# A change to a kernel

A Trainium2 kernel in Tile. Each change is traced through the code before it is run; then its result is given, and at the end why.

## The inputs

From the reference program:

~~~python
D_MODEL = 1024
BATCH = 1
SEQ = 512
DEPTH = 1
D_RNN = 512
RNN_BLOCKS = 8
RNN_BLOCK_DIM = D_RNN // RNN_BLOCKS
CONV_WIDTH = 4
LRU_C = 8.0
N_HEADS = 8
N_KV = 2
HPG = N_HEADS // N_KV
HEAD_DIM = 64
D_ATTN = N_HEADS * HEAD_DIM
D_MIX = D_RNN + D_ATTN
KV_W = N_KV * HEAD_DIM
CMP_LEN = 32
CMP_STRIDE = 16
CMP_HIDDEN = 256
SLC_BLK = 64
SLC_TOPN = 16
WIN = 512
WIN_Q_BLK = 128
SLC_Q_BLK = 64
FORCE_SCORE = 1.0e4
ROPE_THETA = 500000.0
ROPE_DIM = HEAD_DIM // 4
D_FF = -(-8 * D_MODEL // (3 * 256)) * 256
EPS = 1e-6
IN_SIZES = (D_RNN, D_RNN, D_ATTN, KV_W, KV_W, KV_W, KV_W, KV_W, KV_W, 3 * N_HEADS)
D_IN = sum(IN_SIZES)
SPLIT_POINTS = tuple(int(v) for v in np.cumsum(IN_SIZES)[:-1])
kernel_name = "hymba_rglru_nsa_hybrid"
~~~

The reference program's inputs, by name, type and shape:

~~~text
x: float32 [1, 512, 1024]
positions: int32 [1, 512]
attn_norm_w: float32 [1, 1024]
w_in: float32 [1, 1024, 2328]
conv_w: float32 [1, 4, 512]
conv_b: float32 [1, 512]
gate_a_w: float32 [1, 8, 64, 64]
gate_a_b: float32 [1, 512]
gate_x_w: float32 [1, 8, 64, 64]
gate_x_b: float32 [1, 512]
lru_lambda: float32 [1, 512]
q_norm_w: float32 [1, 64]
k_norm_w: float32 [1, 64]
cmp_pos: float32 [1, 32, 64]
cmp_k_w1: float32 [1, 2048, 256]
cmp_k_w2: float32 [1, 256, 64]
cmp_v_w1: float32 [1, 2048, 256]
cmp_v_w2: float32 [1, 256, 64]
rnn_out_norm_w: float32 [1, 512]
attn_out_norm_w: float32 [1, 512]
w_out: float32 [1, 1024, 1024]
ffn_norm_w: float32 [1, 1024]
w_gate: float32 [1, 1024, 2816]
w_up: float32 [1, 1024, 2816]
w_down: float32 [1, 2816, 1024]
~~~

## The kernel

This version passes the check below. Parts that the changes do not touch are left out, as marked.

~~~python
import math
from contextlib import ExitStack
import numpy as np
import concourse.bass as bass
import concourse.tile as tile
from concourse import mybir
from concourse._compat import with_exitstack
from concourse.masks import make_identity
F32 = mybir.dt.float32
F32R = mybir.dt.float32r
BF16 = mybir.dt.bfloat16
I32 = mybir.dt.int32
AF = mybir.ActivationFunctionType
ALU = mybir.AluOpType
AX = mybir.AxisListType
PSUM = bass.MemoryType.PSUM
P = 128
T = 512
D = 1024
DF = 2816
NT = T // P
KC = D // P
HD = 64
NCMP = 31
CST = 16
CLEN = 32
HID = 256
EPS = 1e-6
NEG = -1.0e30
INV_FREQ = [float(v) for v in np.power(np.float64(500000.0), -np.arange(8) * 2.0 / 16.0).astype(np.float32)]
GELU_C0 = math.sqrt(2.0 / math.pi)
GELU_C1 = GELU_C0 * 0.044715
TWO_PI = 2.0 * math.pi
R_ANW, R_CW, R_CB, R_GA, R_GX, R_LAM, R_RW, R_AW, R_POS = 0, 8, 24, 28, 32, 36, 40, 44, 48
N_ROWS = 64
def _split(v, bits):
    m, e = math.frexp(v)
    return math.ldexp(round(m * (1 << bits)), e - bits)
@with_exitstack
def hybrid_layer(ctx, tc, x, pos, pack, w_in, gate_a, gate_x, qnw, knw, ck1, ck2, cv1, cv2, w_out, fnw, w_gate, w_up, w_down, out):
    nc = tc.nc
    V, S, G, PE = nc.vector, nc.scalar, nc.gpsimd, nc.tensor
    cst = ctx.enter_context(tc.tile_pool(name="cst", bufs=1))
    per = ctx.enter_context(tc.tile_pool(name="per", bufs=1))
    qkp = ctx.enter_context(tc.tile_pool(name="qkp", bufs=1))
    pad = ctx.enter_context(tc.tile_pool(name="pad", bufs=1))
    wst = ctx.enter_context(tc.tile_pool(name="wst", bufs=5))
    dram = ctx.enter_context(tc.tile_pool(name="dram", bufs=1, space=bass.MemoryType.DRAM))
    big = ctx.enter_context(tc.tile_pool(name="big", bufs=1))
    sml = ctx.enter_context(tc.tile_pool(name="sml", bufs=4))
    psp = ctx.enter_context(tc.tile_pool(name="psp", bufs=1, space=PSUM))
    cnt = [0]
    def nm(s):
        cnt[0] += 1
        return f"{s}_{cnt[0]}"
    TILES = (3, 2, 1, 0)
    RAWS = 4
    SLOTS = {"qk": 16, "yr": 8, "rt": 8, "y": 4, "tr": 6}
    def bank(s, n):
        return psp.tile([P, 512], F32, tag=f"bank{n}", name=nm(s))
    rota = {}
    def rot(s, banks):
        rota[s] = rota.get(s, -1) + 1
        return bank(s, banks[rota[s] % len(banks)])
    def b2(s, dt=F32, tag="tr"):
        return (qkp if tag == "qk" else big).tile([P, 512], dt, tag=tag, name=nm(s), bufs=SLOTS[tag])
    def small(shape, s, dt=F32, bufs=None):
        return sml.tile(shape, dt, tag=s, name=nm(s), **({} if bufs is None else {"bufs": bufs}))
    def f(ap):
        return ap.bitcast(F32)
    def after(ins, *prev):
        for p in prev:
            tc.add_manual_dep(ins.ins, p.ins.name, mybir.DependencyInfo(mybir.DependencyClass.NoSync, mybir.DependencyReason.DATA), reason="order")
        return ins
    def mm(o, l, r, start, stop, **kw):
        PE.matmul(o, lhsT=l, rhs=r, start=start, stop=stop, **kw)
    def mm3(o, l, r, start, stop, **kw):
        mm(o, l[0], r[0], start, False, **kw)
        mm(o, l[0], r[1], False, False, **kw)
        mm(o, l[1], r[0], False, stop, **kw)
    def tp(o, i, n=P):
        PE.transpose(o, i, ident[:n, :n])
    def lo_of(o, full, hi):
        V.tensor_tensor(out=o, in0=full, in1=f(hi), op=ALU.subtract)
    last = [None]
    def load(out, in_, pinned=False):
        ins = nc.sync.dma_start(out=out, in_=in_)
        if pinned and last[0] is not None:
            after(ins, last[0])
        last[0] = ins
    def weights_in(src, tag):
        raw = wst.tile([P, 4, 256], F32, tag="raw", bufs=RAWS, name=nm("raw"))
        load(raw, src)
        out_ = []
        for u in range(2):
            hi, lo = (b2(n, F32R, tag=tag) for n in ("wxh", "wxl"))
            rv = raw[:, 2 * u : 2 * u + 2].rearrange("p a b -> p (a b)")
            S.copy(hi, rv)
            lo_of(lo, rv, hi)
            out_ += [(hi[:, a * 256 : (a + 1) * 256], lo[:, a * 256 : (a + 1) * 256]) for a in range(2)]
        return out_
    def weights(src, a, b, lo_eng=None, row=None, halves=False):
        raw = wst.tile([P, 1024], F32, tag="raw", bufs=RAWS, name=nm("raw"))
        rv = raw[:, : a * b].rearrange("p (a b) -> p a b", a=a)
        load(rv, src)
        hi = wst.tile([P, 1024], F32R, tag="whi", name=nm("whi"))
        lo = wst.tile([P, 1024], F32R, tag="wlo", name=nm("wlo"))
        n = a * b
        if row is not None:
            for i in range(a):
                cs = slice(i * b, (i + 1) * b)
                S.activation(hi[:, cs], raw[:, cs], AF.Copy, scale=col(row + i))
                V.scalar_tensor_tensor(out=lo[:, cs], in0=raw[:, cs], scalar=col(row + i), in1=f(hi[:, cs]), op0=ALU.mult, op1=ALU.subtract)
        else:
            for c in (slice(0, n // 2), slice(n // 2, n)) if halves else (slice(0, n),):
                S.copy(hi[:, c], raw[:, c])
                if lo_eng is G:
                    S.activation(lo[:, c], raw[:, c], AF.Copy, scale=-1.0)
                    G.dma_start(out=lo[:, c], in_=raw[:, c].bitcast(F32R), accum_op=ALU.add)
                else:
                    (lo_eng or V).tensor_tensor(out=lo[:, c], in0=raw[:, c], in1=f(hi[:, c]), op=ALU.subtract)
        return [tuple(t[:, : a * b].rearrange("p (a b) -> p a b", a=a)[:, i] for t in (hi, lo)) for i in range(a)]
    def x_tile(s):
        return wst.tile([P, 1024], F32, tag="x", name=nm(s), bufs=NT)
    cst.tile([P, 240], F32, name="pad_c")
    pad.tile([P, 16], F32, name="pad_k")
    x_sb = [x_tile("x_sb") for _ in range(NT)]
    x2_dram = dram.tile([T, D], F32, name="x2")
    pk = cst.tile([P, 544], F32, tag="misc", name="pk", bufs=3)[:N_ROWS, :P]
    nc.scalar.dma_start(out=pk, in_=pack)
    pi = cst.tile([8, P], I32, name="pi")
    G.memset(pi, 0)
    def load_x(t):
        load(x_sb[t], x[t * P : (t + 1) * P])
    load_x(0)
    load_x(1)
    ident = cst.tile([P, P], F32, name="ident")
    make_identity(nc, ident)
    ident_b = cst.tile([P, P], BF16, name="ident_b")
    V.tensor_copy(ident_b, ident)
    ones = cst.tile([P, P], F32, name="ones")
    V.memset(ones, 1.0)
    nhalf = cst.tile([P, 16], F32, name="nhalf")
    V.memset(nhalf, -0.5)
    mask_t = cst.tile([P, P], BF16, name="mask_t")
    G.memset(mask_t, 0.0)
    G.affine_select(out=mask_t, in_=mask_t, pattern=[[1, P]], compare_op=ALU.is_ge, fill=NEG, base=0, channel_multiplier=-1)
    blk = cst.tile([4, 4, P], BF16, name="blk")
    G.memset(blk, 1.0)
    G.affine_select(out=blk, in_=blk, pattern=[[-1, 4], [0, P]], compare_op=ALU.is_equal, fill=0.0, base=0, channel_multiplier=1)
    mask_d = cst.tile([P, P], BF16, name="mask_d")
    G.memset(mask_d, 0.0)
    G.affine_select(out=mask_d, in_=mask_d, pattern=[[-1, P]], compare_op=ALU.is_ge, fill=NEG, base=0, channel_multiplier=1)
    mask_x = cst.tile([P, 56], BF16, name="mask_x")
# ... lines 155 to 158 left out
    par = cst.tile([P, N_ROWS], F32, name="par")
    V.tensor_copy(par, ptp[:, :N_ROWS])
    def col(r):
        return par[:, r : r + 1]
    def rsqrt(dst, src, n, w):
        ms = small([P, 16], "ms")[: src.shape[0], :w]
        V.tensor_scalar(ms, src, 1.0 / n, EPS, ALU.mult, ALU.add)
        G.tensor_tensor(out=dst, in0=ms, in1=nhalf[: src.shape[0], :w], op=ALU.pow)
    ar = per.tile([P, 2, 2, KC, T // 2], F32R, name="ar")
    def hT(k, a0, a1):
        if a1 - a0 == T:
            return ar[:, :, 0, k], ar[:, :, 1, k]
        u, o = divmod(a0, T // 2)
        return ar[:, u, 0, k, o : o + a1 - a0], ar[:, u, 1, k, o : o + a1 - a0]
    def wide(ap, n):
        return ap.rearrange("p (u t) -> p u t", u=2) if n == T else ap
    ssx = cst.tile([P, NT], F32, name="ssx")
    rstd = cst.tile([P, NT], F32, name="rstd")
    pins = {}
    def x_half(hf):
        for k in range(0, KC, 2):
            pt = rot("xT", (4, 5, 6, 7))
            for c in range(2):
                for t in range(2):
                    tp(pt[:, (2 * c + t) * P : (2 * c + t + 1) * P], x_sb[2 * hf + t][:, (k + c) * P : (k + c + 1) * P])
            for c in range(2):
                src = pt[:, c * 256 : (c + 1) * 256]
                hi, lo = hT(k + c, hf * 256, (hf + 1) * 256)
                pins["x"] = S.activation(hi, src, AF.Copy, scale=col(R_ANW + k + c))
                V.scalar_tensor_tensor(out=lo, in0=src, scalar=col(R_ANW + k + c), in1=f(hi), op0=ALU.mult, op1=ALU.subtract)
    def x_stats():
        for t in range(NT):
            jk = b2("jk", tag="qk")
            jk2 = b2("jk", tag="qk")
            ss2 = small([P, 2], "ss2")
            after(S.activation(jk, x_sb[t][:, :512], AF.Square, accum_out=ss2[:, 0:1]), pins["x"])
            after(S.activation(jk2, x_sb[t][:, 512:], AF.Square, accum_out=ss2[:, 1:2]), pins["x"])
            V.tensor_tensor(out=ssx[:, t : t + 1], in0=ss2[:, 0:1], in1=ss2[:, 1:2], op=ALU.add)
        rsqrt(rstd, ssx, D, NT)
    def w_in_piece(kk, c0, n):
        return weights(w_in[kk * 256 : (kk + 1) * 256, c0 : c0 + n].rearrange("(a p) n -> p a n", p=P), 2, n, V if c0 in (0, 2048) else G, halves=c0 == 0 and kk == 0)
    def proj_cm(c0, banks):
        acc = [bank("pcm", banks[i]) for i in range(4)]
        def step(w, k, a0, a1):
            for m in range(4):
                l = tuple(p[:, m * P : (m + 1) * P] for p in w)
                mm3(wide(acc[m][:, a0:a1], a1 - a0), l, hT(k, a0, a1), k == 0 and a0 == 0, k == KC - 1 and a1 == T)
        if c0 == 0:
            x_half(0)
# ... lines 208 to 213 left out
            for k in range(4):
                step(ws[k], k, 256, 512)
        for kk in range(2 if c0 == 0 else 0, 4):
            ws = w_in_piece(kk, c0, 512)
            for a in range(2):
                step(ws[a], 2 * kk + a, 0, 256)
                step(ws[a], 2 * kk + a, 256, T)
        return acc
    rbc = cst.tile([P, 544], F32, tag="misc", name="rbc", bufs=3)[:, :T]
    xr_ps = proj_cm(0, (0, 1, 2, 3))
    x_stats()
    dgs = []
    for t in range(NT):
        dg = b2("dg", tag="qk")[:, :P]
        V.tensor_scalar(dg, ident, rstd[:, t : t + 1], None, ALU.mult)
        dgs.append(dg)
    prb = bank("prb", 4)
    for t in range(NT):
        mm(prb[:, t * P : (t + 1) * P], ones, dgs[t], True, True)
    S.copy(rbc, prb)
    load(pi[0:4, :], pos.rearrange("(t p) -> t p", p=P), True)
    cpv = pos.rearrange("(c s) -> s c", s=CST)[CST - 1 : CST, 1:]
    for g in range(2):
        load(pi[4:5, g * CLEN : g * CLEN + NCMP], cpv, True)
    pf = cst.tile([P, 544], F32, tag="misc", name="pf", bufs=3)[:8, :P]
    V.tensor_copy(pf, pi)
    ppf = bank("ppf", 5)
    tp(ppf[:, :8], pf, 8)
    posf = cst.tile([P, 8], F32, name="posf")
    V.tensor_copy(posf, ppf[:, :8])
    ifr = cst.tile([P, 8], F32, name="ifr")
    for i, v in enumerate(INV_FREQ):
        V.memset(ifr[:, i : i + 1], v)
    ang = cst.tile([P, 5, 8], F32, name="ang")
    V.tensor_tensor(out=ang, in0=posf[:, 0:5].unsqueeze(2).to_broadcast([P, 5, 8]), in1=ifr.unsqueeze(1).to_broadcast([P, 5, 8]), op=ALU.mult)
# ... lines 249 to 251 left out
    MAGIC = 12582912.0
    cos16 = cst.tile([P, 5, 2, 8], F32, name="cos16")
    sin16 = cst.tile([P, 5, 2, 8], F32, name="sin16")
    for quarter, dst in ((0.25, cos16), (0.0, sin16)):
# ... lines 256 to 258 left out
        V.tensor_scalar(kq, kq, MAGIC, None, ALU.add)
        V.tensor_scalar(kq, kq, MAGIC, None, ALU.subtract)
        V.scalar_tensor_tensor(out=rd, in0=kq, scalar=-c1, in1=ang, op0=ALU.mult, op1=ALU.add)
        V.scalar_tensor_tensor(out=rd, in0=kq, scalar=-c2, in1=rd, op0=ALU.mult, op1=ALU.add)
        V.scalar_tensor_tensor(out=rd, in0=kq, scalar=-c3, in1=rd, op0=ALU.mult, op1=ALU.add)
# ... lines 264 to 269 left out
    sp2 = cst.tile([P, 4], F32, name="sp2")
    lam = par[:, R_LAM : R_LAM + 4]
    sa = cst.tile([P, 4], F32, name="sp_a")
    sb = cst.tile([P, 4], F32, name="sp_b")
    sc_ = cst.tile([P, 4], F32, name="sp_c")
    sd = cst.tile([P, 4], F32, name="sp_d")
    V.tensor_scalar(sb, lam, -1.0, None, ALU.mult)
    V.tensor_tensor(out=sa, in0=lam, in1=sb, op=ALU.max)
    S.activation(sa, sa, AF.Tanh, scale=1.0 / 32.0)
    V.tensor_scalar(sc_, sa, 1.0, None, ALU.add)
    V.reciprocal(sc_, sc_)
    V.tensor_scalar(sa, sa, -1.0, 1.0, ALU.mult, ALU.add)
    V.tensor_tensor(out=sa, in0=sa, in1=sc_, op=ALU.mult)
    for _ in range(4):
        V.tensor_tensor(out=sa, in0=sa, in1=sa, op=ALU.mult)
    V.tensor_scalar(sc_, sa, 2.0, None, ALU.add)
    V.reciprocal(sc_, sc_)
    V.tensor_tensor(out=sa, in0=sa, in1=sc_, op=ALU.mult)
    V.tensor_tensor(out=sc_, in0=sa, in1=sa, op=ALU.mult)
    V.tensor_scalar(sd, sc_, 1.0 / 17.0, 1.0 / 15.0, ALU.mult, ALU.add)
    for j in (13, 11, 9, 7, 5, 3, 1):
        V.tensor_tensor(out=sd, in0=sd, in1=sc_, op=ALU.mult)
        V.tensor_scalar(sd, sd, 1.0 / j, None, ALU.add)
    V.tensor_tensor(out=sd, in0=sd, in1=sa, op=ALU.mult)
    V.tensor_scalar(sb, sb, 0.0, None, ALU.max)
    V.scalar_tensor_tensor(out=sb, in0=sd, scalar=2.0, in1=sb, op0=ALU.mult, op1=ALU.add)
    V.tensor_scalar(sp2, sb, 2.0, None, ALU.mult)
    sp2n = cst.tile([P, 4], F32, name="sp2n")
    V.tensor_scalar(sp2n, sb, -4.0, None, ALU.mult)
    hb = cst.tile([P, 8], F32, name="hb")
    V.tensor_scalar(hb, par[:, R_GA : R_GA + 8], 0.5, None, ALU.mult)
    rwn = cst.tile([P, 4], F32, name="rwn")
    V.tensor_scalar(rwn, par[:, R_RW : R_RW + 4], -0.5, None, ALU.mult)
    gwr = wst.tile([P, 8, P], F32, tag="raw", bufs=RAWS, name="gwr")
    G.memset(gwr, 0.0)
    for j, gsrc in enumerate((gate_a, gate_x)):
        gv = gsrc.rearrange("(m o) d e -> o d m e", o=2)
        for o in range(2):
            load(gwr[o * 64 : (o + 1) * 64, 4 * j : 4 * j + 4, o * 64 : (o + 1) * 64], gv[o], True)
    gwh = [b2("gwh", F32R, tag="qk") for _ in range(2)]
    gwl = [b2("gwl", F32R, tag="qk") for _ in range(2)]
    for j in range(2):
        src = gwr[:, 4 * j : 4 * j + 4].rearrange("p a b -> p (a b)")
        after(S.copy(gwh[j], src), pins["x"])
        lo_of(gwl[j], src, gwh[j])
    xrs = []
    for m in range(4):
        xr = b2("xr", tag="rt")
        V.tensor_tensor(out=xr, in0=xr_ps[m], in1=rbc, op=ALU.mult)
        xrs.append(xr)
    gr_ps = proj_cm(512, (4, 5, 6, 7))
    xc, xch, xcl = [], [], []
    for m in range(4):
        xr = xrs[m]
        c = b2("xc", tag="rt")
        V.tensor_scalar(c, xr, col(R_CW + 12 + m), col(R_CB + m), ALU.mult, ALU.add)
        for k in (2, 1, 0):
            s = 3 - k
            V.scalar_tensor_tensor(out=c[:, s:], in0=xr[:, : T - s], scalar=col(R_CW + 4 * k + m), in1=c[:, s:], op0=ALU.mult, op1=ALU.add)
        h, l = b2("xch", F32R, tag="qk"), b2("xcl", F32R, tag="qk")
        S.copy(h, c)
        lo_of(l, c, h)
        xc.append(c), xch.append(h), xcl.append(l)
    rsr = cst.tile([P, NT], F32, name="rsr")
    qw = cst.tile([P, HD], F32, name="qw")
    kw = cst.tile([P, HD], F32, name="kw")
# ... lines 336 to 338 left out
    rst2 = cst.tile([P, NT], F32, name="rst2")
    V.scalar_tensor_tensor(out=rst2, in0=rstd, scalar=1.0 / HD, in1=rstd, op0=ALU.mult, op1=ALU.mult)
    def head_rstd(ss, nt):
# ... lines 342 to 344 left out
        V.tensor_tensor(out=ss, in0=ss, in1=rst2[:, :nt].unsqueeze(2).to_broadcast([P, nt, nh]), op=ALU.mult)
# ... lines 346 to 349 left out
        for _ in range(3):
# ... lines 351 to 353 left out
        V.tensor_tensor(out=ss, in0=y, in1=rstd[:, :nt].unsqueeze(2).to_broadcast([P, nt, nh]), op=ALU.mult)
    def rotate(raw, rs, t0, nt, rows=P):
        nh = raw.shape[1]
        hh = nh // nt
        V.tensor_tensor(out=raw, in0=raw, in1=rs.unsqueeze(2).to_broadcast([rows, nh, HD]), op=ALU.mult)
# ... lines 359 to 363 left out
        V.tensor_tensor(out=a_, in0=r[:, :, :, 0:16], in1=ct, op=ALU.mult)
        V.tensor_tensor(out=b_[:, :, :, 8:16], in0=r[:, :, :, 0:8], in1=st[0], op=ALU.mult)
        V.tensor_tensor(out=b_[:, :, :, 0:8], in0=r[:, :, :, 8:16], in1=st[1], op=ALU.mult)
        V.tensor_tensor(out=raw[:, :, 0:16], in0=xa, in1=xb, op=ALU.add)
    def proj_tm(c0, n, banks):
        acc = [bank("ptm", banks[t]) for t in range(NT)]
        for kk in range(4):
            ws = w_in_piece(kk, c0, n)
            for a in range(2):
                k = 2 * kk + a
                for t in range(NT):
                    mm3(acc[t][:, :n], hT(k, t * P, (t + 1) * P), ws[a], k == 0, k == KC - 1)
        return acc
    def dup(ap, nh):
        return ap.unsqueeze(2).to_broadcast([ap.shape[0], nh, 2, HD])
    va = cst.tile([P, NT, 2, 2, HD + 1], F32, tag="va", name="va")
    G.memset(va[:, :, :, :, HD : HD + 1], 1.0)
    def put_v(src, rt, t, br):
        S.activation(va[:, t, br, :, :HD], src, AF.Copy, scale=rt)
    zs = []
    for m in range(4):
        z = b2("z", tag="qk")
        V.tensor_tensor(out=z, in0=gr_ps[m], in1=rbc, op=ALU.mult)
# ... lines 387 to 442 left out
    qss = cst.tile([P, NT, 8], F32, name="qss")
# ... lines 444 to 447 left out
        src = q_ps[t].rearrange("p (h d) -> p h d", d=HD)
        S.activation(sq, src, AF.Square)
        V.tensor_tensor(out=rq, in0=src, in1=qw.unsqueeze(1).to_broadcast([P, 8, HD]), op=ALU.mult)
        V.tensor_reduce(out=qss[:, t], in_=sq, axis=AX.X, op=ALU.add)
# ... lines 452 to 470 left out
    kss = [cst.tile([P, NT, 2], F32, name=f"kss{br}") for br in range(2)]
    def key_part(src, t, br):
        sq = small([P, 2, HD], "ksq", bufs=2)
        sv = src.rearrange("p (h d) -> p h d", d=HD)
        S.activation(sq, sv, AF.Square)
        V.tensor_tensor(out=kraw[br][:, t], in0=sv, in1=kw.unsqueeze(1).to_broadcast([P, 2, HD]), op=ALU.mult)
        V.tensor_reduce(out=kss[br][:, t], in_=sq, axis=AX.X, op=ALU.add)
    sel = cst.tile([P, 2, HD], F32, name="sel")
# ... lines 479 to 503 left out
        rt = rstd[:, t : t + 1]
# ... lines 505 to 513 left out
    for j in range(2):
        kts = []
        for g in range(2):
# ... lines 517 to 519 left out
            kt = cst.tile([P, 544], F32, tag="misc", name=nm("cmpT"), bufs=3)
# ... lines 521 to 538 left out
    for t in range(NT):
        rt = rstd[:, t : t + 1]
# ... lines 541 to 543 left out
        gt = cst.tile([P, 2, 4, 3], F32, name=f"gates{t}")
# ... lines 545 to 548 left out
        V.tensor_scalar(gtf, gtf, 0.5, 0.5, ALU.mult, ALU.add)
        gates.append(gt)
    q2v = ar[:, 0].rearrange("p a k t -> p (a k t)").rearrange("p (s n) -> p s n", n=T)
    q2 = [None] * NT
    for t in TILES:
        q2[t] = [q2v[:, 2 * t + g] for g in range(2)]
        for g in range(2):
# ... lines 556 to 561 left out
    kcT = cst.tile([P, 2, 2, CLEN], F32R, name="kcT")
    vz = cst.tile([64, 2, HD], F32, name="vz")
# ... lines 564 to 566 left out
    for j in range(2):
        w1, w2 = ((ck1, ck2), (cv1, cv2))[j]
        w2s = cst.tile([P, 2, HD], F32, tag="w2s", name=nm("w2s"), bufs=2)
        w2ss.append(w2s)
        load(w2s, w2.rearrange("(a p) n -> p a n", p=P), True)
        ph = bank("ph", 1 - j)[:64, :HID]
        for kk in range(4):
            tag = ("raw", "whi", "wlo")[(4 * j + kk) % 3]
            raw = wst.tile([P, 4, HID], F32, tag=tag, name=nm("raw"), **({"bufs": RAWS} if tag == "raw" else {}))
            load(raw, w1[kk * 512 : (kk + 1) * 512].rearrange("(a p) n -> p a n", p=P))
            for i in range(4):
                u, o = divmod(4 * kk + i, 8)
                mm(ph, cmp_ops[j][u][:, o * 64 : (o + 1) * 64], raw[:, i], kk == 0 and i == 0, kk == 3 and i == 3)
        phs.append(ph)
        for c in range(2):
            wr[j] += weights(w_out[c * 256 : (c + 1) * 256, j * 512 : (j + 1) * 512].rearrange("(a p) n -> p a n", p=P), 2, 512)
    for j in range(2):
        ph, w2s = phs[j], w2ss[j]
        hz = b2("hz")[:64, :HID]
        hu = b2("hu")[:64, :HID]
        S.copy(hz, ph)
        G.tensor_tensor(out=hu, in0=hz, in1=hz, op=ALU.mult)
        G.tensor_scalar(hu, hu, GELU_C1, GELU_C0, ALU.mult, ALU.add)
        G.tensor_tensor(out=hu, in0=hu, in1=hz, op=ALU.mult)
        S.activation(hu, hu, AF.Tanh)
        V.scalar_tensor_tensor(out=hz, in0=hu, scalar=1.0, in1=hz, op0=ALU.add, op1=ALU.mult)
        pt = bank("hTp", 1)
        for a in range(2):
            tp(pt[:, a * 64 : (a + 1) * 64], hz[:, a * P : (a + 1) * P], 64)
        hTt = small([P, 2, 64], "hTt", bufs=2)
        S.activation(hTt.rearrange("p a b -> p (a b)"), pt[:, :128], AF.Copy, scale=0.5)
        po = bank("cmo", 1)
        for a in range(2):
            mm(po[:64, :HD], hTt[:, a], w2s[:, a], a == 0, a == 1)
        if j == 0:
            kr = small([64, 1, HD], "kr", bufs=1)
            S.copy(kr.rearrange("p a b -> p (a b)"), po[:64, :HD])
            kq = small([64, HD], "kqs", bufs=1)
            cs = small([64, 1], "cs", bufs=1)
# ... lines 606 to 610 left out
            src = kr.to_broadcast([64, 2, HD])
            S.copy(kd2[:, 0], src)
            V.tensor_tensor(out=kd2[:, 1], in0=src, in1=f(kd2[:, 0]), op=ALU.subtract)
            pk2 = bank("kcTp", 1)
            for a in range(2):
                tp(pk2[:, a * 64 : (a + 1) * 64], f(kd2[:, a].rearrange("p a d -> p (a d)")), 64)
            S.copy(kcT.rearrange("p g a c -> p a g c"), pk2[:, :128].rearrange("p (a g c) -> p a g c", a=2, g=2))
        else:
            for g in range(2):
                rows = slice(g * CLEN, (g + 1) * CLEN)
                S.copy(vz[rows, g], po[rows, :HD])
    for hf in range(2):
        ws = wr[hf]
# ... lines 624 to 629 left out
    fbc = cst.tile([P, D], F32, tag="fbc", name="fbc")
    load(fbc, fnw.to_broadcast([P, D]), True)
    def cmp_scores(i):
        gt = gates[i]
        pc = bank("pc", 1)
        scv = pc.rearrange("p (a n) -> p a n", a=8)
        mm(pc.rearrange("p (a c) -> p a c", c=CLEN), ident_b, mask_x[:, 24 - 8 * i : 56 - 8 * i].unsqueeze(1).to_broadcast([P, 16, CLEN]), True, False)
        for h in range(4):
            for g in range(2):
                q = qT[i][g][:, h * P : (h + 1) * P]
                mm(scv[:, 2 * h + g], q, kcT[:, g].rearrange("p a c -> p (a c)"), False, h == 3 and g == 1)
        sc8 = b2("pcs")[:, :256].rearrange("p (a c) -> p a c", c=CLEN)
        S.copy(sc8, scv[:, :, CLEN:])
        V.tensor_tensor(out=sc8, in0=scv[:, :, :CLEN], in1=sc8, op=ALU.add)
        mx = small([P, 8], "mx")
        V.tensor_reduce(out=mx, in_=sc8, axis=AX.X, op=ALU.max)
        V.tensor_scalar(mx, mx, -1.0e20, None, ALU.max)
        pcs = sc8
        V.tensor_tensor(out=pcs, in0=sc8, in1=mx.unsqueeze(2).to_broadcast([P, 8, CLEN]), op=ALU.subtract)
        S.activation(pcs, pcs, AF.Exp)
        sm = small([P, 8], "sm")
        V.tensor_reduce(out=sm, in_=pcs, axis=AX.X, op=ALU.add)
        V.tensor_scalar(sm, sm, 1.0e-30, None, ALU.max)
        V.reciprocal(sm, sm)
        V.tensor_tensor(out=sm.rearrange("p (h g) -> p h g", g=2), in0=sm.rearrange("p (h g) -> p h g", g=2),
                        in1=gt[:, :, :, 0].rearrange("p g h -> p h g"), op=ALU.mult)
# ... lines 656 to 659 left out
        pct = b2("pct")[:64]
        S.copy(pct, pt[:64])
        oc = bank("oc", 1)
        for h in range(4):
            mm(oc[:, h * P : (h + 1) * P], pct[:, h * P : (h + 1) * P], vz.rearrange("p g d -> p (g d)"), h == 0, h == 3)
        oc_sb = b2("oc_sb", tag="y")
        S.copy(oc_sb, oc)
        return oc_sb.rearrange("p (h g d) -> p h g d", h=4, g=2)
    def front(i, g, br):
        nk = (i + 1) * P
        n = max(256, nk)
        per_bank = 2 if n == 256 else 1
        kh = kT[2 * br + g][0]
        r0 = 64 + 32 * br
        nmx = small([P, 4], "nmx")
        banks = []
        def bank_step(b):
            sb_ = rot("s", (6, 7))
            banks.append(sb_)
            sv = sb_[:, : n * per_bank].rearrange("p (h k) -> p h k", k=n)
            for hj in range(per_bank):
                q = qT[i][g][:, (b * per_bank + hj) * P : (b * per_bank + hj + 1) * P]
                mm(sv[:, hj], q, kh[:, :n], True, False)
                mm(sv[:, hj, i * P : nk], ident_b, mask_d, False, True)
            V.tensor_reduce(out=nmx[:, b * per_bank : (b + 1) * per_bank], in_=sv[:, :, :nk], axis=AX.X, op=ALU.max, negate=True)
        def rows():
            pm = banks[-1]
            tp(pm[:4, :P], nmx)
            V.tensor_tensor(out=q2[i][g][r0 : r0 + 4].rearrange("p (h q) -> p h q", q=P), in0=pm[:4, :P].unsqueeze(1).to_broadcast([4, 4, P]),
                            in1=blk, op=ALU.mult)
        return [lambda b=b: bank_step(b) for b in range(4 // per_bank)] + [rows]
    acc = {}
    def back(i, g, br):
        kh, kl = kT[2 * br + g]
        def block(j):
# ... lines 695 to 698 left out
            ks = slice(j * P, (j + 1) * P)
            mm(st, kh[:, ks], qT[i][g], True, False)
            mm(st, kl[:, ks], q2[i][g], False, j < i)
            if j == i:
                mm(st.rearrange("p (h q) -> p h q", q=P), ident_b, mask_t.unsqueeze(1).to_broadcast([P, 4, P]), False, True)
            pe = b2("pe", tag="rt")
            S.activation(pe, st, AF.Exp)
            for h in range(4):
                mm(po[:, h * (HD + 1) : (h + 1) * (HD + 1)], pe[:, h * P : (h + 1) * P], va[:, j, br, g], j == 0 and h == 0, j == i and h == 3)
        return [lambda j=j: block(j) for j in range(i + 1)]
    y_of = {}
    ys = {}
    def merge(i, g, br):
# ... lines 712 to 715 left out
        V.tensor_tensor(out=cf, in0=cf, in1=gates[i][:, g, :, 1 + br], op=ALU.mult)
        cb = cf.unsqueeze(2).to_broadcast([P, 4, HD])
        if i not in y_of:
            y_of[i] = b2("y", tag="y")
        y = y_of[i].rearrange("p (g h d) -> p g h d", g=2, d=HD)[:, g]
        if br == 0:
            V.tensor_tensor(out=y, in0=ov[:, :, :HD], in1=cb, op=ALU.mult)
        else:
            for h in range(4):
                V.scalar_tensor_tensor(out=y[:, h], in0=ov[:, h, :HD], scalar=cf[:, h : h + 1], in1=y[:, h], op0=ALU.mult, op1=ALU.add)
            G.tensor_tensor(out=y, in0=y, in1=pcs_of[i][:, :, g], op=ALU.add)
    def finish(i):
        y = y_of[i]
        ssy = small([P, 1], "ssy")
        jk = b2("ysq")
        S.activation(jk, y, AF.Square, accum_out=ssy)
        ra = small([P, 1], "ra")
        rsqrt(ra, ssy, 512, 1)
        pt = bank("yTp", 0)
        for c in range(4):
            tp(pt[:, c * P : (c + 1) * P], y[:, c * P : (c + 1) * P])
        yh, yl = b2("yh", F32R), b2("yl", F32R)
        S.copy(yh, pt)
        lo_of(yl, pt, yh)
        ys[i] = yh, yl, ra
# ... lines 741 to 745 left out
    def out_proj(i):
        yh, yl, ra = ys[i]
        for hf in range(2):
            pw = bank("pw", 0)
            for c in range(4):
                mm3(pw, (yh[:, c * P : (c + 1) * P], yl[:, c * P : (c + 1) * P]), wo[hf][c], c == 0, c == 3)
            xs = x_sb[i][:, hf * 512 : (hf + 1) * 512]
            V.scalar_tensor_tensor(out=xs, in0=pw, scalar=ra, in1=xs, op0=ALU.mult, op1=ALU.add)
        load(x2_dram[i * P : (i + 1) * P], x_sb[i])
    def quad(u, k0):
        return tuple([ar[:, u, a, k0 + c] for c in range(4)] for a in range(2))
    B = {"11": quad(1, 0), "21": quad(1, 4), "22": quad(0, 4), "T4": quad(0, 0)}
    quads = {n: tuple(ar[:, u, a, k0 : k0 + 4] for a in range(2)) for n, (u, k0) in {"11": (1, 0), "21": (1, 4), "22": (0, 4), "T4": (0, 0)}.items()}
    xn_of = {}
    tt_of = {}
    def norm2(i):
        late = i < 2
        ss2 = small([P, 2], "ss2")
        xn = [b2("xn") if late else x_sb[i][:, hf * 512 : (hf + 1) * 512] for hf in range(2)]
        for hf in range(2):
            S.activation(xn[hf] if late else b2("jk"), x_sb[i][:, hf * 512 : (hf + 1) * 512], AF.Square, accum_out=ss2[:, hf : hf + 1])
        s1 = small([P, 1], "s1")
        V.tensor_tensor(out=s1, in0=ss2[:, 0:1], in1=ss2[:, 1:2], op=ALU.add)
        r2 = small([P, 1], "r2")
        rsqrt(r2, s1, D, 1)
        def put(src, name):
            pt = rot("h2p" + "ab"[late], (0, 1, 2, 3) if late else (0,))
            for c in range(4):
                tp(pt[:, c * P : (c + 1) * P], src[:, c * P : (c + 1) * P])
            pv = pt.rearrange("p (c q) -> p c q", q=P)
            cs = slice((i % 2) * P, (i % 2 + 1) * P)
            if name in quads:
                dst = [(tuple(z[:, :, cs] for z in quads[name]), pv)]
            else:
                dst = [(tuple(tt_of[name][a][h].rearrange("p (c q) -> p c q", c=2)[:, :, cs] for a in range(2)), pv[:, 2 * h : 2 * h + 2]) for h in range(2)]
            for (dh, dl), p in dst:
                S.copy(dh, p)
                V.tensor_tensor(out=dl, in0=p, in1=f(dh), op=ALU.subtract)
        def normed(hf):
            V.scalar_tensor_tensor(out=xn[hf], in0=x_sb[i][:, hf * 512 : (hf + 1) * 512], scalar=r2, in1=fbc[:, hf * 512 : (hf + 1) * 512], op0=ALU.mult, op1=ALU.mult)
        if not late:
            xn_of[i] = xn
            for hf in range(2):
                normed(hf)
                put(xn[hf], ("11", "21")[hf])
            return
        xo = xn_of[i + 2]
        normed(1)
        normed(0)
        t3, t2 = b2("t3"), b2("t2")
        if "T1" not in B:
            for n in ("T1", "T2", "T3"):
                tt_of[n] = [[b2(n, F32R, tag="qk") for _ in range(2)] for _ in range(2)]
                B[n] = tuple([z[c // 2][:, c % 2 * 256 : c % 2 * 256 + 256] for c in range(4)] for z in tt_of[n])
        V.tensor_tensor(out=t3, in0=xn[1], in1=xn[0], op=ALU.subtract)
        V.tensor_tensor(out=xn[0], in0=xo[0], in1=xn[0], op=ALU.subtract)
        V.scalar_tensor_tensor(out=t2, in0=xn[1], scalar=-1.0, in1=xn[0], op0=ALU.mult, op1=ALU.subtract)
        V.scalar_tensor_tensor(out=xo[1], in0=t2, scalar=-1.0, in1=xo[1], op0=ALU.mult, op1=ALU.subtract)
        for src, n in ((t2, "T2"), (xn[0], "T1"), (t3, "T3"), (xo[1], "T4"), (xn[1], "22")):
            put(src, n)
    units = [(i, g, br) for i in TILES for br in range(2) for g in range(2)]
    AHEAD = 2
    pcs_of = {}
    for n in range(len(units) + AHEAD):
        fr, bk = [], []
        if n < len(units):
            fr = front(*units[n])
            if units[n][1:] == (1, 0):
                fr.append(lambda i=units[n][0]: pcs_of.__setitem__(i, cmp_scores(i)))
        if n >= AHEAD:
            u = units[n - AHEAD]
            bk = back(*u)
        for z in range(max(len(fr), len(bk))):
            for st in (fr, bk):
                if z < len(st):
                    st[z]()
        if n >= AHEAD:
            merge(*u)
            if u[1:] == (1, 1):
                finish(u[0])
            elif u[1:] == (1, 0) and u[0] != TILES[0]:
                out_proj(u[0] + 1)
                if u[0] != TILES[-1]:
                    norm2(u[0] + 1)
    out_proj(TILES[-1])
    norm2(TILES[-2])
    norm2(TILES[-1])
    NU = DF // P
    EARLY = 7
    A = [dict() for _ in range(NU)]
    hold = [None] * NU
    gs = []
    def w_cols(src, u, t):
        load(t.rearrange("p (c n) -> p c n", n=P), src[:, u * P : (u + 1) * P].rearrange("(c p) n -> p c n", p=P))
    chain = {}
    def pin(k, i):
        if k in chain:
            after(i, chain[k])
        chain[k] = i
    def split(src, hi, lo, by_dma=False):
        pin("S", S.copy(hi, src))
        if by_dma:
            pin("S", S.activation(lo, src, AF.Copy, scale=-1.0))
            pin("G", G.dma_start(out=lo, in_=src.bitcast(F32R), accum_op=ALU.add))
        else:
            pin("V", V.tensor_tensor(out=lo, in0=src, in1=f(hi), op=ALU.subtract))
        return [(hi[:, c * P : (c + 1) * P], lo[:, c * P : (c + 1) * P]) for c in range(src.shape[1] // P)]
    def pair4(s):
        return wst.tile([P, 1024], F32R, tag="whi", name=nm(s + "h")), wst.tile([P, 1024], F32R, tag="wlo", name=nm(s + "l"))
    def gate_weights(u):
        r1 = wst.tile([P, 1024], F32, tag="raw", bufs=RAWS, name=nm("r1")) if u < EARLY and u not in ahead else x_tile("r1")
        w_cols(w_gate, u, r1)
        return r1
    def set_gate(u, r1, by_dma):
        o = split(r1, *pair4("g"), by_dma)
        A[u]["11"], A[u]["12"] = o[:4], o[4:]
    def up_weights(u):
        r2 = wst.tile([P, 1024], F32, tag="raw", bufs=RAWS, name=nm("r2"))
        w_cols(w_up, u, r2)
        return r2
    def set_sums(u, r1, r2):
        s1 = cst.tile([P, 544], F32, tag="misc", name=nm("s1w"), bufs=3)[:, :512]
        if u % 2:
            t = cst.tile([P, 2, 520], F32R, tag="va", name=nm("s1p"))
            p1 = t[:, 0, :512], t[:, 1, :512]
        else:
            t = cst.tile([P, D], F32R, tag="fbc", name=nm("s1p"))
            p1 = t[:, :512], t[:, 512:]
        a11, a12, a21, a22 = r1[:, :512], r1[:, 512:], r2[:, :512], r2[:, 512:]
        pin("V", V.tensor_tensor(out=s1, in0=a21, in1=a22, op=ALU.add))
        pin("V", V.tensor_tensor(out=a21, in0=a21, in1=a11, op=ALU.add))
        pin("V", V.tensor_tensor(out=a11, in0=s1, in1=a11, op=ALU.add))
        pin("V", V.tensor_tensor(out=a12, in0=a11, in1=a12, op=ALU.add))
        o = split(r1, *pair4("s"))
        A[u]["S2"], A[u]["S4"] = o[:4], o[4:]
        A[u]["S1"] = split(s1, *p1)
        o = split(r2, *pair4("t"), True)
        A[u]["S3"], A[u]["22"] = o[:4], o[4:]
    def product(o, u, a, b, start):
        for c in range(4):
            mm3(o, A[u][a][c], tuple(z[c] for z in B[b]), start and c == 0, c == 3, skip_group_check=not start)
    def half(s, n):
        return bank(s, n)[:, :256]
    acc_a, acc_b, acc_c = {}, {}, {}
    def finish_unit(u):
        gate, up, s1, v2, ft = hold[u]
        if u < EARLY:
            V.tensor_tensor(out=up[:, 256:], in0=acc_b[u], in1=s1, op=ALU.add)
        V.tensor_tensor(out=gate[:, :256], in0=acc_c[u], in1=v2, op=ALU.add)
        S.activation(ft, gate, AF.Tanh, scale=0.5)
        V.scalar_tensor_tensor(out=gate, in0=ft, scalar=1.0, in1=gate, op0=ALU.add, op1=ALU.mult)
        if u < EARLY:
            V.scalar_tensor_tensor(out=gs[u], in0=gate, scalar=-0.5, in1=up, op0=ALU.mult, op1=ALU.mult)
        else:
            V.scalar_tensor_tensor(out=gs[u][:, :256], in0=gate[:, :256], scalar=-0.5, in1=up[:, :256], op0=ALU.mult, op1=ALU.mult)
            V.scalar_tensor_tensor(out=gs[u][:, 256:], in0=gate[:, 256:], scalar=-0.5, in1=acc_b[u], op0=ALU.mult, op1=ALU.mult)
    gtags = ["yr"] * 8 + ["y"] * 4 + ["rt"] * 8 + ["qk"] * 2
    def g_tile():
        gs.append(b2("g", tag=gtags.pop(0)))
    ahead = {}
    for u in range(EARLY):
        set_gate(u, gate_weights(u), True)
        acc_a[u] = half("fa", 4 + u % 4)
        product(acc_a[u], u, "11", "11", True)
        g_tile()
        S.copy(gs[u][:, :256], acc_a[u])
        product(acc_a[u], u, "12", "21", False)
        S.copy(gs[u][:, 256:], acc_a[u])
        ahead[u] = gs[u]
    for u in range(NU + 1):
        if u < NU:
            r1 = gate_weights(u)
            r2 = up_weights(u)
            if u >= EARLY:
                g_tile()
                set_gate(u, r1, False)
            set_sums(u, r1, r2)
            xa, up = b2("xa"), b2("up")
            if u < EARLY:
                s1 = ahead[u][:, :256]
                acc_b[u] = half("fb", 2 * (u % 2))
        if EARLY <= u < NU:
            acc_a[u] = half("fa", 4 + u % 4)
            product(acc_a[u], u, "12", "21", True)
            s1 = xa[:, :256]
            acc_b[u] = half("fb", 2 * (u % 2))
            product(acc_b[u], u, "11", "11", True)
            S.copy(s1, acc_b[u])
            V.tensor_tensor(out=gs[u][:, 256:], in0=acc_a[u], in1=s1, op=ALU.add)
        if u > 0:
            product(acc_b[u - 1], u - 1, "22", "T4", False)
            product(acc_c[u - 1], u - 1, "S4", "22", False)
            finish_unit(u - 1)
        if u < NU:
            product(acc_b[u], u, "S2", "T2", u < EARLY)
            v2 = xa[:, 256:]
            v3 = up[:, :256]
            if u < EARLY:
                V.tensor_tensor(out=v2, in0=acc_b[u], in1=s1, op=ALU.add)
            else:
                S.copy(v2, acc_b[u])
            acc_c[u] = half("fc", 2 * (u % 2) + 1)
            product(acc_c[u], u, "S1", "T1", True)
            product(acc_b[u], u, "S3", "T3", False)
            if u < EARLY:
                V.tensor_tensor(out=v3, in0=acc_b[u], in1=s1, op=ALU.add)
            else:
                S.copy(v3, acc_b[u])
            V.tensor_tensor(out=v3, in0=acc_c[u], in1=v3, op=ALU.add)
            hold[u] = gs[u], up, s1, v2, xa
    NK = DF // P
    TAIL = 4
    gl_tags = ["tr"] * 2 + ["yr"] * 8 + ["y"] * 4 + ["rt"] * 8
    gh_at = []
    for n in ("11", "21"):
        gh_at += [z[:, c : c + 2].rearrange("p c q -> p (c q)") for z in quads[n] for c in (0, 2)]
    for n in ("T2", "T1", "T3"):
        gh_at += [z for a in tt_of[n] for z in a]
    gh_at += [z[:, c : c + 2].rearrange("p c q -> p (c q)") for z in quads["T4"] for c in (0, 2)]
    gh = []
    for k in range(NK):
        h = gh_at[k]
        S.copy(h, gs[k])
        l = b2("gl", F32R, tag=gl_tags[k])
        lo_of(l, gs[k], h)
        gh.append((h, l))
    for hf in range(2):
        pieces = [[(0, 512)] for _ in range(NT)]
        banks = iter(((6, 7, 4, 0), (5, 1, 2, 3, 6))[hf])
        if hf == 0:
            xr = []
        if hf == 1:
            pieces[-1] = [(0, 256), (256, 512)]
        accs = [[bank("fd", next(banks)) for _ in pieces[t]] for t in range(NT)]
        def step(k, t, n, w):
            a0, a1 = pieces[t][n]
            mm3(accs[t][n][:, : a1 - a0], tuple(z[:, t * P : (t + 1) * P] for z in gh[k]), tuple(z[:, a0:a1] for z in w), k == 0, k == NK - 1)
        wl = {}
        HEAD = 6 if hf == 0 else 0
        for kk in range(NK // 2):
            ws = weights(w_down[kk * 256 : (kk + 1) * 256, hf * 512 : (hf + 1) * 512].rearrange("(a p) n -> p a n", p=P), 2, 512)
            if hf == 0 and kk >= 4 and len(xr) < NT:
                t = len(xr)
                xr.append(x_tile("xr"))
                load(xr[t], x2_dram[t * P : (t + 1) * P])
            for a in range(2):
                wl[2 * kk + a] = ws[a]
            if 2 * kk + 2 < HEAD:
                continue
            ks = range(HEAD) if 2 * kk + 2 == HEAD else range(2 * kk, 2 * kk + 2)
            for ts in ((0, 1), (2, 3)) if len(ks) > 2 else ((0, 1, 2, 3),):
                for k in ks:
                    if k < NK - TAIL:
# ... lines 999 to 1008 left out
def kernel(**inputs):
# ... lines 1010 to 1023 left out
    }
    nc = _bacc.Bacc("TRN2", target_bir_lowering=False, num_devices=1, dynamic_dma_scratch_size=2048)
    arrays, args = {}, []
    for name, v in ins.items():
        v = np.ascontiguousarray(v)
        arrays[f"in_{name}_dram"] = v
        args.append(nc.dram_tensor(f"in_{name}_dram", v.shape, mybir.dt.from_np(v.dtype), kind="ExternalInput").ap())
    o = nc.dram_tensor("out_0_dram", (T, D), F32, kind="ExternalOutput").ap()
    with tile.TileContext(nc, schedule_with_timeline_sim=True) as tc:
        hybrid_layer(tc, *args, o)
    r = _run(nc, [arrays], core_ids=[0])
    return np.asarray(r.results[0]["out_0_dram"]).reshape(1, T, D)
~~~

## The check

Each version is built for the chip and then run in the instruction-level simulator with its race detector on. The run must end, and the outputs must be finite and agree with the reference within bounds. A version can fail by a data race, a semaphore race, a deadlock, NaN or inf, wrong values, a read of memory that it has not written, or a refusal by the build. The simulator fills memory that was never written with NaN and refuses most reads of bytes that still belong to an earlier tile. Tile gives a tile its slot at its first write; tiles of one tag take their slots in the order in which the code first writes them, while other ready work may be reordered; a deadlock over slots is found when the kernel is built.

## Change 1, to the kernel above

~~~diff
--- before.py
+++ after.py
@@ -42,11 +42,10 @@
     V, S, G, PE = nc.vector, nc.scalar, nc.gpsimd, nc.tensor
     cst = ctx.enter_context(tc.tile_pool(name="cst", bufs=1))
     per = ctx.enter_context(tc.tile_pool(name="per", bufs=1))
-    qkp = ctx.enter_context(tc.tile_pool(name="qkp", bufs=1))
+    big = ctx.enter_context(tc.tile_pool(name="big", bufs=1))
     pad = ctx.enter_context(tc.tile_pool(name="pad", bufs=1))
     wst = ctx.enter_context(tc.tile_pool(name="wst", bufs=5))
     dram = ctx.enter_context(tc.tile_pool(name="dram", bufs=1, space=bass.MemoryType.DRAM))
-    big = ctx.enter_context(tc.tile_pool(name="big", bufs=1))
     sml = ctx.enter_context(tc.tile_pool(name="sml", bufs=4))
     psp = ctx.enter_context(tc.tile_pool(name="psp", bufs=1, space=PSUM))
     cnt = [0]
@@ -54,7 +53,7 @@
         cnt[0] += 1
         return f"{s}_{cnt[0]}"
     TILES = (3, 2, 1, 0)
-    RAWS = 4
+    RAWS = 8
     SLOTS = {"qk": 16, "yr": 8, "rt": 8, "y": 4, "tr": 6}
     def bank(s, n):
         return psp.tile([P, 512], F32, tag=f"bank{n}", name=nm(s))
@@ -63,7 +62,7 @@
         rota[s] = rota.get(s, -1) + 1
         return bank(s, banks[rota[s] % len(banks)])
     def b2(s, dt=F32, tag="tr"):
-        return (qkp if tag == "qk" else big).tile([P, 512], dt, tag=tag, name=nm(s), bufs=SLOTS[tag])
+        return big.tile([P, 512], dt, tag=tag, name=nm(s), bufs=SLOTS[tag])
     def small(shape, s, dt=F32, bufs=None):
         return sml.tile(shape, dt, tag=s, name=nm(s), **({} if bufs is None else {"bufs": bufs}))
     def f(ap):
@@ -121,7 +120,7 @@
                     (lo_eng or V).tensor_tensor(out=lo[:, c], in0=raw[:, c], in1=f(hi[:, c]), op=ALU.subtract)
         return [tuple(t[:, : a * b].rearrange("p (a b) -> p a b", a=a)[:, i] for t in (hi, lo)) for i in range(a)]
     def x_tile(s):
-        return wst.tile([P, 1024], F32, tag="x", name=nm(s), bufs=NT)
+        return wst.tile([P, 1024], F32, tag="raw", name=nm(s), bufs=RAWS)
     cst.tile([P, 240], F32, name="pad_c")
     pad.tile([P, 16], F32, name="pad_k")
     x_sb = [x_tile("x_sb") for _ in range(NT)]
@@ -758,6 +757,7 @@
     quads = {n: tuple(ar[:, u, a, k0 : k0 + 4] for a in range(2)) for n, (u, k0) in {"11": (1, 0), "21": (1, 4), "22": (0, 4), "T4": (0, 0)}.items()}
     xn_of = {}
     tt_of = {}
+    rest = []
     def norm2(i):
         late = i < 2
         ss2 = small([P, 2], "ss2")
@@ -794,15 +794,18 @@
         normed(0)
         t3, t2 = b2("t3"), b2("t2")
         if "T1" not in B:
-            for n in ("T1", "T2", "T3"):
-                tt_of[n] = [[b2(n, F32R, tag="qk") for _ in range(2)] for _ in range(2)]
+            tags = ["qk"] * 6 + ["yr"] * 4 + ["y"] * 2
+            for n in ("T2", "T1", "T3"):
+                tt_of[n] = [[b2(n, F32R, tag=tags.pop(0)) for _ in range(2)] for _ in range(2)]
                 B[n] = tuple([z[c // 2][:, c % 2 * 256 : c % 2 * 256 + 256] for c in range(4)] for z in tt_of[n])
+        V.tensor_tensor(out=xo[0], in0=xo[0], in1=xn[0], op=ALU.subtract)
+        V.scalar_tensor_tensor(out=t2, in0=xn[1], scalar=-1.0, in1=xo[0], op0=ALU.mult, op1=ALU.subtract)
+        put(t2, "T2")
+        put(xo[0], "T1")
         V.tensor_tensor(out=t3, in0=xn[1], in1=xn[0], op=ALU.subtract)
-        V.tensor_tensor(out=xn[0], in0=xo[0], in1=xn[0], op=ALU.subtract)
-        V.scalar_tensor_tensor(out=t2, in0=xn[1], scalar=-1.0, in1=xn[0], op0=ALU.mult, op1=ALU.subtract)
+        put(t3, "T3")
         V.scalar_tensor_tensor(out=xo[1], in0=t2, scalar=-1.0, in1=xo[1], op0=ALU.mult, op1=ALU.subtract)
-        for src, n in ((t2, "T2"), (xn[0], "T1"), (t3, "T3"), (xo[1], "T4"), (xn[1], "22")):
-            put(src, n)
+        rest.append(lambda: (put(xo[1], "T4"), put(xn[1], "22")))
     units = [(i, g, br) for i in TILES for br in range(2) for g in range(2)]
     AHEAD = 2
     pcs_of = {}
@@ -825,13 +828,13 @@
                 finish(u[0])
             elif u[1:] == (1, 0) and u[0] != TILES[0]:
                 out_proj(u[0] + 1)
-                if u[0] != TILES[-1]:
-                    norm2(u[0] + 1)
+                norm2(u[0] + 1)
     out_proj(TILES[-1])
-    norm2(TILES[-2])
     norm2(TILES[-1])
+    for z in rest:
+        z()
     NU = DF // P
-    EARLY = 7
+    EARLY = 4
     A = [dict() for _ in range(NU)]
     hold = [None] * NU
     gs = []
@@ -853,14 +856,14 @@
     def pair4(s):
         return wst.tile([P, 1024], F32R, tag="whi", name=nm(s + "h")), wst.tile([P, 1024], F32R, tag="wlo", name=nm(s + "l"))
     def gate_weights(u):
-        r1 = wst.tile([P, 1024], F32, tag="raw", bufs=RAWS, name=nm("r1")) if u < EARLY and u not in ahead else x_tile("r1")
+        r1 = x_tile("r1")
         w_cols(w_gate, u, r1)
         return r1
     def set_gate(u, r1, by_dma):
         o = split(r1, *pair4("g"), by_dma)
         A[u]["11"], A[u]["12"] = o[:4], o[4:]
     def up_weights(u):
-        r2 = wst.tile([P, 1024], F32, tag="raw", bufs=RAWS, name=nm("r2"))
+        r2 = x_tile("r2")
         w_cols(w_up, u, r2)
         return r2
     def set_sums(u, r1, r2):
@@ -887,24 +890,29 @@
     def half(s, n):
         return bank(s, n)[:, :256]
     acc_a, acc_b, acc_c = {}, {}, {}
+    tanh_of, v3_of = [], []
     def finish_unit(u):
         gate, up, s1, v2, ft = hold[u]
         if u < EARLY:
             V.tensor_tensor(out=up[:, 256:], in0=acc_b[u], in1=s1, op=ALU.add)
         V.tensor_tensor(out=gate[:, :256], in0=acc_c[u], in1=v2, op=ALU.add)
-        S.activation(ft, gate, AF.Tanh, scale=0.5)
+        tanh_of.append(S.activation(ft, gate, AF.Tanh, scale=0.5))
         V.scalar_tensor_tensor(out=gate, in0=ft, scalar=1.0, in1=gate, op0=ALU.add, op1=ALU.mult)
         if u < EARLY:
             V.scalar_tensor_tensor(out=gs[u], in0=gate, scalar=-0.5, in1=up, op0=ALU.mult, op1=ALU.mult)
         else:
             V.scalar_tensor_tensor(out=gs[u][:, :256], in0=gate[:, :256], scalar=-0.5, in1=up[:, :256], op0=ALU.mult, op1=ALU.mult)
             V.scalar_tensor_tensor(out=gs[u][:, 256:], in0=gate[:, 256:], scalar=-0.5, in1=acc_b[u], op0=ALU.mult, op1=ALU.mult)
-    gtags = ["yr"] * 8 + ["y"] * 4 + ["rt"] * 8 + ["qk"] * 2
+    gtags = ["yr"] * 4 + ["qk"] * 8 + ["rt"] * 8 + ["y"] * 2
     def g_tile():
         gs.append(b2("g", tag=gtags.pop(0)))
     ahead = {}
+    kept = {}
     for u in range(EARLY):
-        set_gate(u, gate_weights(u), True)
+        r1 = gate_weights(u)
+        set_gate(u, r1, False)
+        if u < 2:
+            kept[u] = r1
         acc_a[u] = half("fa", 4 + u % 4)
         product(acc_a[u], u, "11", "11", True)
         g_tile()
@@ -914,7 +922,7 @@
         ahead[u] = gs[u]
     for u in range(NU + 1):
         if u < NU:
-            r1 = gate_weights(u)
+            r1 = kept[u] if u in kept else gate_weights(u)
             r2 = up_weights(u)
             if u >= EARLY:
                 g_tile()
@@ -950,12 +958,12 @@
             if u < EARLY:
                 V.tensor_tensor(out=v3, in0=acc_b[u], in1=s1, op=ALU.add)
             else:
-                S.copy(v3, acc_b[u])
+                v3_of.append(S.copy(v3, acc_b[u]))
             V.tensor_tensor(out=v3, in0=acc_c[u], in1=v3, op=ALU.add)
             hold[u] = gs[u], up, s1, v2, xa
     NK = DF // P
     TAIL = 4
-    gl_tags = ["tr"] * 2 + ["yr"] * 8 + ["y"] * 4 + ["rt"] * 8
+    gl_tags = ["tr"] * 2 + ["yr"] * 4 + ["qk"] * 8 + ["rt"] * 8
     gh_at = []
     for n in ("11", "21"):
         gh_at += [z[:, c : c + 2].rearrange("p c q -> p (c q)") for z in quads[n] for c in (0, 2)]
@@ -965,7 +973,7 @@
     gh = []
     for k in range(NK):
         h = gh_at[k]
-        S.copy(h, gs[k])
+        after(S.copy(h, gs[k]), tanh_of[-2] if k < 2 else v3_of[-1] if k < 6 else tanh_of[-1])
         l = b2("gl", F32R, tag=gl_tags[k])
         lo_of(l, gs[k], h)
         gh.append((h, l))
~~~

### Trace

1. The diff, hunk by hunk.
 - Pool `qkp` goes and `big` moves up; `b2` draws every tag from `big`, with `SLOTS` unchanged.
 - `RAWS` goes 4→8, and `x_tile` now uses tag "raw" instead of "x".
 - `norm2`: T2/T1/T3 tiles take tags qk×6, yr×4, y×2; the difference for T1 is written into `xo[0]`; puts T2, T1, T3 are at once, while T4 and "22" go into `rest`.
 - Unit loop: `norm2(1)` now runs inside the loop, and `rest` runs after `norm2(0)`.
 - `EARLY` goes 7→4; gate/up raws come from `x_tile`; early `set_gate` no longer uses the DMA; `kept` holds r1 for u=0,1.
 - `gtags` and `gl_tags` are reassigned; `tanh_of` and `v3_of` record instructions, and the `gh` copies get order edges on ScalarE.

2. Space. Before, `wst` had raw 4×4096 + x 4×4096 bytes per partition; now raw is 8×4096. Equal. Every raw tile is 4096 bytes: [P,1024], [P,4,256], [P,8,128] in F32. The qk slots move from one pool to another, 16×2048 either way. The total does not grow.

3. Tag "raw": can four long-lived `x_sb` tiles starve it? They hold 4 of 8 slots, so projections keep 4 slots, as with the old `RAWS`. Slots come at first write, in code order, from whichever is free, and each projection's weight raw dies after its hi/lo split. `x_sb[0..1]` die in `norm2`; `x_sb[3]` and `x_sb[2]` live as `xo` until `rest`, which is traced before the first gate load. Later, `xr` holds 4 and the `w_down` raws rotate through 4. No starvation here.

4. `kept`. Does r1 survive unmodified to `set_sums`? `set_gate(u, r1, False)` does `S.copy(hi, src)` and a VectorE subtract into `lo`; `src` is only read. `set_sums(0, kept[0], r2)` then modifies it in place, with nothing left to read the original. Two slots are kept, plus r1 for u=2,3, then r2: inside 8. For u=2,3 `kept` lacks the key, so gate weights are loaded again.

5. `norm2` arithmetic. Old: t3 = xn1−xn0; xn0 ← xo0−xn0; t2 = −xn1−xn0; xo1 ← −t2−xo1. New: xo0 ← xo0−xn0; t2 = −xn1−xo0; t3 = xn1−xn0 with xn0 untouched; xo1 ← −t2−xo1. T1 is put from `xo[0]`. The same values result. The lambda closes over `put`, `xo`, `xn`, locals of each separate call, so i=1 and i=0 keep their own `cs`.

6. Are the inputs of `norm2(1)` ready? The loop calls `norm2(u[0]+1)` at u=(2,1,0), (1,1,0), (0,1,0), that is for 3, 2, 1. `xn_of[3]` was set at the first. `norm2(0)` after the loop needs `xn_of[2]`, set at the second. `out_proj(1)` directly precedes `norm2(1)`. The order is sound.

7. Does the early `norm2(1)` overwrite attention storage? `q2v = ar[:, 0]` splits into slots of 512; `q2[0]` is slots 0 and 1, which are a=0, k=0..3, the same bytes as "T4". These are still needed by `back(0, g, 1)`. The T4 put, and "22" at k=4..7, are in `rest`, after all units. T1–T3 lie outside `ar`. That closes it.

8. Tag y (4 slots) at `norm2(1)`: `y_of[0]` exists since `merge(0,0,0)`, and `oc_sb` of tile 0 lives until `merge(0,1,1)`. `y_of[1]` ended in `finish(1)`. Live 2, T3 takes 2, total 4. No further y until g tiles 20 and 21, when the attention two are dead: 2+2=4. Exact fit.

9. Tag qk at that point. The allocations of `qT` and `kT` are in lines left out. T takes six; with one tile per `qT[i][g]` and hi/lo for four `kT`, 16 are used, and the six of `qT[1..3]` are dead because all units of tile 1 precede. Those counts cannot be confirmed from print. Tag yr takes four; no printed line of the attention loop uses yr, and `wo` is defined out of sight. Nothing printed contradicts the choice.

10. Tag tr (6). `norm2(1)`: two xn, t3, t2 = 4. Afterwards only xn[1] survives, for `rest`. `finish(0)`: ysq, yh, yl bring it to 4. `norm2(0)`, after `out_proj(0)` releases yh and yl: old xn[1] + xn, xn, t3, t2 = 5. Fits.

11. PSUM. Puts of `norm2(1)` use banks 0, 1, 2 while the unit loop still runs. Is a bank open across the call? `merge(0,1,0)` has just consumed its accumulator, the next `back` is traced in the following iteration, and `cmp_scores(0)` is complete in code order. `pw` of `out_proj(1)` was read. Each bank tag therefore has a linear order, and `norm2(0)` starts at bank 3.

12. T completeness. For i=1 `cs` is 128:256, for i=0 it is 0:128, both for every c, so all 256 columns per c are written before the products read them.

13. g tiles: yr 4 + qk 8 + rt 8 + y 2 = 22 = `NU`. Peaks with T: yr 4+4=8, qk 6+8=14, rt 8, y 4. `gl_tags`: 2+4+8+8=22. First trip k=0,1: tr, freed by earlier units. k=2 needs yr: gs[0], gs[1] are dead, two free. k=5: gs[2], gs[3] freed by their own `lo_of`; fits. k=6: qk has 2 spare plus gs[4], gs[5]. k=14: rt has gs[12], gs[13] dead. Last k=21 takes rt with gs[19] dead. T tiles stay, since `gh_at` places h there.

14. Order edges. `tanh_of[-2]` is unit 20's, traced at u=21; `v3_of[-1]` is u=21's, as 21≥EARLY; `tanh_of[-1]` is unit 21's. All precede the copies in code and sit on ScalarE, so no cycle. The edges are NoSync and only order issue; the data dependence on `gs[k]` and the write-after-read on B operands stay tracked by access.

15. `EARLY`=4: `acc_a` of u=0..3 uses banks 4–7, each copied out by `S.copy`; u=4 returns to bank 4. At u=4, `acc_b[3]` (bank 2) and `acc_b[4]` (bank 0) differ. whi/wlo: at u≥4, three pairs plus S4 and "22" of u−1 = 5 of 5; in the early loop only one pair per unit. Dropping the DMA accumulate removes one writer; the VectorE subtract reads and writes SBUF F32/F32R, the form `split` already has.

16. Weighing. No fault follows from the printed lines. The riskiest new access is the T tiles' first write inside the unit loop, over slots that attention may still hold; the y count (2+2), the deferral of T4 and "22" through `rest`, and the exhausted `qT[1..3]` close it as far as shown. A residual chance remains of a slot deadlock through unseen qk or yr users. A pass is forecast.

Verdict before the run: it passes the check (chance of passing: 80 in 100).

### Result

The version passed the check.

## Why change 1 passed

A near version produced NaN or inf:

~~~text
NonfiniteError: dt.float32@sT_618_3234_set:[[512, 128], [1, 512]]_acted has 4469 nonfinite elements, 6.81915283203125%
~~~

From that version to this one:

~~~diff
--- before.py
+++ after.py
@@ -758,4 +758,5 @@
     xn_of = {}
     tt_of = {}
+    rest = []
     def norm2(i):
         late = i < 2
@@ -805,6 +806,5 @@
         put(t3, "T3")
         V.scalar_tensor_tensor(out=xo[1], in0=t2, scalar=-1.0, in1=xo[1], op0=ALU.mult, op1=ALU.subtract)
-        put(xo[1], "T4")
-        put(xn[1], "22")
+        rest.append(lambda: (put(xo[1], "T4"), put(xn[1], "22")))
     units = [(i, g, br) for i in TILES for br in range(2) for g in range(2)]
     AHEAD = 2
@@ -832,4 +832,6 @@
     out_proj(TILES[-1])
     norm2(TILES[-1])
+    for z in rest:
+        z()
     NU = DF // P
     EARLY = 4
~~~

The fragile place is `norm2(1)`, now called in the unit loop after `merge(0,1,0)`. Two units of tile 0 remain, (0,0,1) and (0,1,1); their `front` calls are already traced, so both `q2[0][g]` hold live rows. `q2v` cuts `ar[:, 0]` into slots of 512, and slots 0 and 1 (`q2[0]`) are a=0, k=0..3: the a=0 half of `"T4": quad(0, 0)`.

In the near version `put(xo[1], "T4")` stood in `norm2`, so for i=1 it wrote columns 128:256 of each of those k. In code order, the two remaining `back` units then multiply `kl` by overwritten `q2[i][g]`. Tile orders the accesses faithfully, so there is no race, only a wrong operand.

The message names an activation result on a 128 by 512 tile called sT; 4469 of 65536 is 6.819%. That is likely `S.activation(pe, st, AF.Exp)` with its scores shifted out of range; the allocation of `st` is left out.

Here `rest.append(lambda: (put(xo[1], "T4"), put(xn[1], "22")))` runs after the loop, when no `back` remains. In the kernel before the change, `norm2(TILES[-2])` itself stood after the loop. The rule comes from the code: a manual view that aliases live bytes must be written after its last reader.

The trace in hindsight. Step 7 decided it: it found that `q2[0]` is still needed by the remaining `back` units and that `rest` moves T4 behind them. One phrase there is too wide: "the same bytes as "T4"". T4 covers a=0 and a=1; only the a=0 half is `q2[0]`, and the a=1 half is slots 4 and 5, `q2[2]`, dead by then. The finding stands.

The slot counts in steps 8, 10, 13 and 15 recount correctly. Step 9 rested on unprinted `qT`, `kT` and `wo` allocations, and step 11 on the unprinted accumulator bank of `back`. The pass settles that this build finds no slot deadlock there and that this simulator run meets no conflict; it settles nothing on the chip.

To carry over. When a write is moved earlier into a loop, map its destination view to every other view of the same storage, and check that the units still to run read none of those bytes.
